# Two-layer encoder with window pooling, memory attention, causal attention and gated feed-forward

A Trainium2 kernel in raw Bass, and a series of changes to it. Each change is traced through the code, then its result is given.

Python code first builds one list, `steps`, and each engine then walks that list and emits its own part of every step, so each queue keeps the list's order. Weight panels arrive by DMA in the four slots of `RAW`; ScalarE writes the high part to `WH`, VectorE the remainder to `WL`, and TensorE adds three products per chunk into one half of `ACCP`, which VectorE empties, for the groups in `evac`. The `turn` transposes and norm sums are numbered jobs that alternate between the two halves of `MISC`; attention scores, numbered as units, take the same halves in pairs. Most finished tiles leave through stores on the GpSimd queue. Counting semaphores such as `lo_ready`, `hi_ready`, `panel_used`, `acc_free` and `misc_free` order the engines, also where several tensors share the same SBUF bytes.

## The inputs

The reference program's inputs, by name, type and shape:

~~~text
x_prompt: float32 [1, 512, 1024]
x_sample: float32 [1, 64, 1024]
state_pool: float32 [1, 1, 15, 512]
cache_fox_k: float32 [1, 256, 8, 64]
cache_fox_v: float32 [1, 256, 8, 64]
cache_fox_logf: float32 [1, 256, 8]
cache_mem_k: float32 [2, 1, 256, 4, 128]
cache_mem_v: float32 [2, 1, 256, 4, 128]
mem_prompt: float32 [1, 256, 1024]
g_mix: float32 [2, 1024]
w_in: float32 [2, 1024, 1024]
w_out: float32 [2, 1024, 1024]
q_norm_mem: float32 [2, 128]
g_mem: float32 [2, 1024]
w_mem_kv: float32 [2, 1024, 1024]
k_norm_mem: float32 [2, 128]
w_pool: float32 [1, 4, 128, 128]
pool_scale: float32 [1, 512]
q_norm_fox: float32 [1, 64]
g_kv: float32 [1024]
w_kv: float32 [1024, 1032]
k_norm_fox: float32 [64]
b_f: float32 [8]
g_ffn: float32 [2, 1024]
w_gu: float32 [2, 1024, 5632]
w_down: float32 [2, 2816, 1024]
~~~

## The kernel

This version passes the check below. Parts that the changes do not touch are left out, as marked.

~~~python
from contextlib import ExitStack
import numpy as np
import concourse.bass as bass
from concourse import mybir
F32 = mybir.dt.float32
F32R = mybir.dt.float32r
BF16 = mybir.dt.bfloat16
ACT = mybir.ActivationFunctionType
ALU = mybir.AluOpType
AX = mybir.AxisListType
P = 128
EPS = 1e-6
WINDOWS = (2, 4, 8, 16)
NEG = -1.0e38
RAW_SLOTS = 4
SPLIT_SLOTS = 2
def at(base, per=0, i=0):
    if isinstance(i, int) or per == 0:
        return base + (per * i if per else 0)
    return i * per + base
class Step:
    def __init__(self, kind=None, p=None, g=None, view=None, ncol=None, moving=None, evac=None, c=None,
                 first=None, xs=None, layer=None, s=None, buf=None, width=None, m=None, n=None, gain=None,
                 block=None, name=None, t=None, o=None, jobs=None, ys=None, y=None, mh=None, r=None,
                 which=None, nsub=None, final=None, body=None, z=None, rjob=None, j=None, att=None, u=None,
                 h=None, e=None, per=None, nq=None, nk=None, last=None, two=None, rows=None, units=None):
        self.kind = kind
        self.p = p
# ... lines 29 to 37 left out
        self.s = s
        self.buf = buf
        self.width = width
        self.m = m
        self.n = n
# ... lines 43 to 70 left out
def encoder_kernel(nc, ins, outs):
    x_prompt, x_sample = ins["x_prompt"], ins["x_sample"]
    D = x_prompt.shape[2]
    L = x_prompt.shape[1]
    LS = x_sample.shape[1]
    T = L + LS
    KC = D // P
    DEPTH = ins["w_in"].shape[0]
    FF = ins["w_down"].shape[1]
    FC = FF // P
    MT_TOK = ins["mem_prompt"].shape[1]
    MK = MT_TOK // P
    HIST = ins["state_pool"].shape[2]
    PAST = ins["cache_fox_k"].shape[1]
    PK = PAST // P
    FH = ins["cache_fox_k"].shape[2]
    FD = ins["cache_fox_k"].shape[3]
    W2 = D // 2
    HC = W2 // P
    HALF = T // 2
    TT = L // P
    NT = TT + 1
    assert L % P == 0 and LS == 64 and DEPTH == 2 and HC == 4 and FD == 64 and FC % 2 == 0
    assert TT == 4 and MK == 2 and PK == 2 and HALF <= 512
    SUB = [(FC + 3 - s) // 4 for s in range(4)]
    SUB0 = [sum(SUB[:s]) for s in range(4)]
    assert sum(SUB) == FC and max(SUB) <= KC
    steps = []
    count = {"panel": 0, "acc": 0, "job": 0, "sq": 0, "xs": 0, "ys": 0, "unit": 0, "normed": 0, "store": 0,
             "zero": 0, "win": 0, "r": 0, "h": 0, "rm": 0, "msq": 0, "pool": 0, "bank": 0}
    panel_shape = []
    units_before, sq_of_norm, branch_bank = {}, {}, {}
    def take(what, n=1):
        count[what] += n
        if what == "job":
            for m in range(count["job"] - n, count["job"]):
                units_before[m] = count["unit"]
        return count[what] - n
    def add(kind, **f):
        s = Step(kind=kind, **f)
        steps.append(s)
        return s
    def panel(view, nk, ncol=P):
        p = take("panel")
        panel_shape.append((nk, ncol))
        return p
    def group(view, ncol, moving, evac, **f):
        p = panel(view, KC, ncol)
        g = take("acc")
        add("group", p=p, g=g, view=view, ncol=ncol, moving=moving, **f)
        add("evac", p=p, g=g, evac=evac, **f)
        return g
    def square(buf, c, g, width):
        return add("square", s=take("sq"), buf=buf, c=c, g=g, width=width).s
    def norm(s, buf, c, gain, width, block):
        n = add("norm", s=s, m=take("job"), n=take("normed"), buf=buf, c=c, gain=gain,
                width=width, block=block, layer=layer).n
        sq_of_norm[n] = s
        return n
    def turn(name, **f):
        return add("turn", name=name, m=take("job"), **f).m
    def store(name, **f):
        return add("store", name=name, o=take("store"), **f).o
    def resid(layer, which, nsub, pbase):
        f = dict(units=count["unit"], layer=layer, which=which, nsub=nsub, p=pbase, g=take("acc", KC), o=count["store"],
                 final=layer == DEPTH - 1 and which == "down", body=4 if nsub == 1 else 2)
        if f["final"]:
            f.update(m=take("job", KC))
        else:
            f.update(xs=take("xs", KC), s=take("sq", KC), z=take("zero"), rjob=rjob[0])
        add("resid", **f)
    rjob = [0]
    marks = {}
    def colsof(w, n0, n1):
        return lambda: w[:, :, n0:n1]
# ... lines 146 to 151 left out
    def attend(layer, branches):
        twos = []
        def chunk(kind, tiles, c, pairs):
            bank = take("bank")
            for n, pair in enumerate(pairs):
                units = []
                for h, t in pair:
                    keys = MT_TOK if kind == "mem" else (P * (t + 1) if t < TT else PAST + LS)
                    per = 1 if kind == "mem" else 2
                    units.append(Step(kind="unit", att=kind, u=take("unit"), h=h, t=t, c=h // per, e=h % per, per=per,
                                      nq=P if t < TT else LS, nk=keys, layer=layer, j=bank))
                twos.append(Step(kind="two", rows=units, first=not twos, last=n == len(pairs) - 1, layer=layer,
                                 j=bank, c=c, t=tiles, att=kind))
            return bank
        for kind, heads in branches:
            base_c = HC if kind == "mem" else 0
            if kind == "mem":
                chunk(kind, TT, base_c, [[(h, TT), (h + 1, TT)] for h in heads if h % 2 == 0])
                for h in heads:
                    branch_bank[layer, base_c + h] = chunk(kind, 0, base_c + h, [[(h, t), (h, t + 1)] for t in range(0, TT, 2)])
            else:
                chunk(kind, TT, base_c, [[(h, TT), (h + 1, TT)] for h in heads if h % 2 == 0])
                for c in range(len(heads) // 2):
                    branch_bank[layer, c] = chunk(kind, 0, c, [[(2 * c, t), (2 * c + 1, t)] for t in range(TT)])
        before = dict(jobs=count["job"], s=count["sq"], g=count["acc"])
        lag = lambda n, by: twos[n - by] if 0 <= n - by < len(twos) else None
        for n in range(len(twos) + 4):
            new, scaled, turned, valued, closed = (lag(n, by) for by in range(5))
            if closed and closed.last:
                add("branch_hi", two=closed)
            if new:
                add("scores", two=new, m=before["jobs"], s=before["s"], g=before["g"])
            if closed and closed.last:
                add("branch_lo", two=closed)
            if scaled:
                add("scale_probs", two=scaled)
            for e in range(2):
                if new:
                    add("exp", r=new.rows[e])
                if turned:
                    add("turn_probs", r=turned.rows[e], first=turned.first and e == 0, g=before["g"])
            if valued:
                add("values", two=valued, g=before["g"])
    xsq_of = {}
    for layer in range(DEPTH):
        fill, pend = [], []
        def spread(n):
            for _ in range(min(n, len(fill))):
                fill.pop(0)()
        def normed_head(kind, c, g, width, then=None):
            def squares(turn_):
                s = square(kind, c, g, width)
                norms.append(lambda: norm(s, kind, c, kind, width, kind in ("fq", "fk")))
                if then is not None:
                    thens.append(then)
            return squares
        def step_group(n, make):
            make()
            for z in [z for z in pend if z[0] <= n and z[2] != "sq"]:
                pend.remove(z)
                z[1](n)
            while norms:
                done = norms.pop(0)()
                if thens:
                    f = thens.pop(0)
                    if f is not None:
                        pend.append((n + 1, f(done), "turn"))
            for z in [z for z in pend if z[0] <= n + 1 and z[2] == "sq"][:1]:
                pend.remove(z)
                z[1](n + 1)
        norms, thens = [], []
        if layer == 0:
# ... lines 224 to 226 left out
            for c in range(KC):
                if c in (0, KC // 2):
                    add("first_panel", p=c // (KC // 2))
                add("split_x0", c=c, xs=take("xs"))
            for c in range(KC):
                square("x0", c, None, T)
            xsq_of[0] = count["sq"]
        add("load_mem", layer=layer, p=count["panel"])
        def mem_split(c):
            return lambda: add("mem_split", layer=layer, c=c, s=take("msq"), jobs=marks["memt", layer])
        now = 0
        order = [c for k in range(HC) for c in ((HC - 1 - k, HC + k) if layer == 0 else (HC + k, k))]
        for n, c in enumerate(order):
            kind = "q" if c >= HC else ("u" if layer == 0 else "fq")
            def make(n=n, c=c, kind=kind):
                g = group(colsof(w_in[layer], c * P, (c + 1) * P), P, "x", kind, c=c % HC,
                          first=n == 0, xs=layer * 2 * KC, layer=layer)
                if n == 0:
                    rjob[0] = take("job")
                    steps.insert(len(steps) - 1, Step(kind="r", m=rjob[0], r=take("r"), s=xsq_of[layer], layer=layer))
                    marks["r"] = steps[-2] if layer == 0 else None
                if n == 1:
                    steps[-2].r = marks["r"]
                if kind == "u":
                    def windows(turn_):
                        pn = take("pool")
                        add("windows", c=c, n=pn, g=count["acc"], o=take("win", c + 4))
                        def product_(turn_):
                            add("pool", c=c, m=take("job"), y=take("ys"), n=pn)
                        pend.append((turn_ + 1, product_, "pool"))
                    pend.append((n + 1, windows, "win"))
                else:
                    pend.append((n + 2, normed_head(kind, c % HC, g, T, None), "sq"))
            step_group(now, make)
            now += 1
            if n == 1 and layer == 0:
                marks["hist"] = turn("hist")
            if n == 1:
                for t in range(MK):
                    turn("mem", t=t, layer=layer)
                marks["memt", layer] = count["job"]
                fill += [mem_split(c_) for c_ in range(KC)]
                fill.append(lambda: add("load_caches", layer=layer, m=marks["memt", layer], mh=(layer + 1) * KC))
                fill.append(lambda: add("rm", m=take("job"), r=take("rm")))
                if layer == 1:
                    fill += [lambda c_=c_: add("split_kv", c=c_, ys=take("ys")) for c_ in range(KC)]
            if n >= 1:
                spread(2 if layer == 0 else 3)
        for c in range(2 * HC):
            kind = "mk" if c < HC else "mv"
            def make(c=c, kind=kind):
                g = group(colsof(w_mem[layer], c * P, (c + 1) * P), P, "m", kind, c=c % HC,
                          first=c == 0, xs=layer * KC, layer=layer)
                if kind == "mk":
                    pend.append((now + 1, normed_head("mk", c, g, MT_TOK,
                                                      lambda n_: lambda turn_: turn("mk", c=c, n=n_, layer=layer)), "sq"))
                else:
                    pend.append((now + 1, lambda turn_: turn("mv", c=c % HC, g=g, layer=layer), "turn"))
            step_group(now, make)
            now += 1
            spread(1)
        if layer == 0:
            assert not fill
            turn("state")
            store("state", m=count["job"])
            turn("cmk", layer=layer)
            while pend:
                step_group(now, lambda: None)
                now += 1
            store("mem", layer=layer, m=count["job"])
        else:
            for c in [2 * HC] + list(range(2 * HC)):
                kind = "fk" if c < HC else ("fv" if c < 2 * HC else "gate")
                ncol = P if c < 2 * HC else FH
                def make(c=c, kind=kind, ncol=ncol):
                    spread(len(fill))
                    g = group(colsof(w_kv, c * P, c * P + ncol), ncol, "y", kind, c=c % HC,
                              first=kind == "gate", xs=0, layer=layer)
                    def stored(n_):
                        def turned(turn_):
                            m = turn("fk", c=c, n=n_)
                            store("fk", c=c, m=m)
                        return turned
                    if kind == "fk":
                        pend.append((now + 1, normed_head("fk", c, g, T, stored), "sq"))
                    elif kind == "fv":
                        pend.append((now + 1, lambda turn_: turn("fv", c=c % HC, g=g), "turn"))
                    else:
                        def gates(turn_):
                            turn("gate", g=g)
                            add("log_sigmoid", m=count["job"])
                            store("logf")
                            turn("cfk")
                            turn("cmk", layer=layer)
                            pend.append((turn_ + 2, lambda t_: add("cumsum", m=take("job")), "cumsum"))
                        pend.append((now + 1, gates, "turn"))
                step_group(now, make)
                now += 1
                if c == 1:
                    store("mem", layer=layer, m=count["job"])
            while pend:
                step_group(now, lambda: None)
                now += 1
            store("fv", m=count["job"])
        attend(layer, [("mem", range(HC))] if layer == 0 else [("mem", range(HC)), ("fox", range(FH))])
        p = count["panel"]
        for n in range(KC):
            panel(None, KC)
        resid(layer, "out", 1, p)
        p = count["panel"]
        for n in range(2 * FC):
            panel(None, KC)
        add("up", layer=layer, p=p, g=take("acc", 2 * FC), j=take("h", FC), xs=layer * 2 * KC + KC,
            m=take("job"), r=take("r"), s=count["sq"])
        rjob[0] = count["job"] - 1
        p = count["panel"]
        for n in range(KC):
            for s in range(4):
                panel(None, SUB[s])
        resid(layer, "down", 4, p)
        xsq_of[layer + 1] = count["sq"]
    NPANEL = count["panel"]
    GATE_STEPS = 8
    F_STEPS = 7
    DVE_CONSTS = 6 + sum(w - 1 for w in WINDOWS)
    base = 16640
    ctx = ExitStack()
    with ctx:
        def place(name, shape, dt, offset):
            return nc.alloc_sbuf_tensor_at(name, shape, dt, offset=offset)
        XB = KC * T * 4
# ... lines 358 to 365 left out
        X = place("X", [P, KC, T], F32, o_x)
        XH = place("XH", [P, KC, T], F32R, o_xh)
        XL = place("XL", [P, KC, T], F32R, o_xh + XB)
        HH = place("HH", [P, FC, T], F32R, o_hh)
        HL = place("HL", [P, FC, T], F32R, o_hl)
        RAW = place("RAW", [P, RAW_SLOTS, KC, P], F32, o_raw)
        WH = place("WH", [P, SPLIT_SLOTS, KC, P], F32R, o_wh)
        WL = place("WL", [P, SPLIT_SLOTS, KC, P], F32R, o_wl)
        top = [o_e]
        def small(name, shape, dt):
            size = 2 if dt == BF16 else 4
            for n in shape[1:]:
                size *= n
            size = (size + 31) // 32 * 32
            t = place(name, shape, dt, top[0])
            top[0] += size
            assert top[0] <= 229344, name
            return t
        R = small("R", [P, T], F32)
        RM = small("RM", [P, MT_TOK], F32)
        SQ = small("SQ", [P, 2, T], F32)
        ACC = small("ACC", [P, T], F32)
        TG = small("TG", [P, T], F32)
        TU = small("TU", [P, T], F32)
        TGU = [TG, TU]
        MSQ = [slice(0, MT_TOK), slice(MT_TOK, 2 * MT_TOK)]
        IDENT = small("IDENT", [P, P], F32)
        ONES = small("ONES", [P, P], F32)
        BLK = small("BLK", [P, P], F32)
        IDB = small("IDB", [P, P], BF16)
        MASK = small("MASK", [P, P], BF16)
        NVEC = 8 * 7 + 4 + HC + 2
        VROW = small("VROW", [NVEC, P], F32)
        VEC = small("VEC", [P, NVEC], F32)
        GQ = small("GQ", [P, 4], F32)
        BF = small("BF", [FH, 1], F32)
        EPSC = small("EPSC", [P, 2], F32)
        INVC = small("INVC", [P, HC, 16], F32)
        STAT = small("STAT", [P, 3, 4], F32)
        FP = small("FP", [96, L + PAST + LS], BF16)
        NFP = small("NFP", [96, L + PAST + LS], BF16)
        CL = small("CL", [P, PK, FH], F32)
        G_MIX, G_FFN, G_KV, G_MEM = 0, 16, 32, 40
        QN_M, KN_M, PSC, QN_F, KN_F = 56, 58, 60, 64, 65
# ... lines 410 to 412 left out
        MB = KC * MT_TOK * 4
        MH = place("MH", [P, KC, MT_TOK], F32R, a0)
        ML = place("ML", [P, KC, MT_TOK], F32R, b0)
        MTR = place("MTR", [P, KC, MT_TOK], F32, a0 + MB)
        MRAW = place("MRAW", [P, MK, D], F32, b0 + MB)
        UW = HIST + L + HIST + LS
        U = place("U", [P, HC, UW], F32, a0 + 2 * MB)
        FQ = place("FQ", [P, HC, T], F32, a0 + 2 * MB)
        o_l3 = a0 + 2 * MB + HC * UW * 4
        L3 = place("L3", [P, NT + PK, 96], F32, o_l3)
        WP = place("WP", [P, HC, P], F32, o_l3)
        TRI = place("TRI", [P, L], F32, o_l3 + (NT + PK) * 96 * 4)
        assert o_l3 + (NT + PK) * 96 * 4 + L * 4 <= o_hl
        ZQ = place("ZQ", [P, HC, T], F32, b0 + 2 * MB)
        o_cfv = b0 + 2 * MB + HC * T * 4
        CFV = place("CFV", [P, PK, W2], F32, o_cfv)
        HRAW = place("HRAW", [HIST, W2], F32, o_cfv)
        SEL = place("SEL", [96, FH, P], BF16, o_cfv + PK * W2 * 4)
        assert o_cfv + PK * W2 * 4 + FH * P * 2 <= o_raw
        PR = place("PR", [P, 6, 512], F32, a0)
        FT = place("FT", [96, L + PAST + LS], F32, a0)
        PT = place("PT", [P, 4, 512], F32, b0)
        STG = [place("STG0", [P, NT, P], F32, b0 + MB + 4096), place("STG1", [P, NT, P], F32, a0 + MB + 4096)]
        CMK = place("CMK", [P, MK, W2], F32, a0 + MB)
        CFK = place("CFK", [P, PK, W2], F32, a0 + MB + 4096)
        PST = place("PST", [HIST, 2, W2], F32, a0 + MB + 4096)
        CMV = place("CMV", [P, MK, W2], F32, b0 + MB)
        XR = place("XR", [P, TT, D], F32, o_hh)
        XRS = place("XRS", [LS, D], F32, o_hl)
        FK = place("FK", [P, HC, T], F32, c0)
        PW = place("PW", [P, 2, UW], F32, o_hl + XB // 2)
        o_vt = c0 + HC * T * 4
        VT = place("VT", [P, NT, W2], F32, o_vt)
        MKTOK = place("MKTOK", [P, MK, W2], F32, o_vt)
        PD = place("PD", [P, 2, T], F32, o_hh + XB // 2)
        o_c1 = o_vt + NT * W2 * 4
        CFKT = place("CFKT", [P, HC, PAST], F32, o_c1)
        MKT = place("MKT", [P, HC, MT_TOK], F32, o_c1 + 4096)
        MV = place("MV", [P, MK, W2], F32, o_c1 + 8192)
        CMKT = place("CMKT", [P, HC, MT_TOK], F32, o_c1 + 12288)
        YST = [place(f"YST{k}", [P, NT, P], F32, c0 + k * NT * P * 4) for k in range(2)]
        assert o_c1 + 16384 <= o_hh
        LG = small("LG", [P, 6, NT, FH], F32)
        ACCP = ctx.enter_context(nc.psum_tensor("ACCP", [P, 2, 2, 512], F32))
        MISC = ctx.enter_context(nc.psum_tensor("MISC", [P, 2, 2, 512], F32))
        def sem(name):
            return ctx.enter_context(nc.semaphore(name))
# ... lines 460 to 494 left out
        def halves(w):
            return [(0, w)] if w <= 512 and w != T else [(0, HALF), (HALF, T)]
        def moving_of(kind):
            return {"x": (XH, XL, xl_ready, T), "y": (HH, HL, yl_ready, T),
                    "m": (MH, ML, ml_ready, MT_TOK)}[kind]
        def scores_bank(r):
            return MISC[0:r.nq, (r.u // 2) % 2, r.u % 2]
        def turned_bank(r, g):
            return ACCP[:, g % 2, r.u % 2]
        def values_bank(j, layer):
            return ACCP[:, (attend_g[layer] + 1) % 2, j % 2]
        attend_g = {s.two.layer: s.g for s in steps if s.kind == "scores"}
        BUF = {"q": ZQ, "fq": FQ, "mk": MKT, "fk": FK}
        def r_scale(act, a, m, r):
            for k, (lo, hi) in enumerate(halves(T)):
                a.activation(R[:, lo:hi], MISC[:, m % 2, k, 0:hi - lo], ACT.Ln, bias=EPSC[:, 0:1], scale=1.0 / D)\
                    .then_inc(misc_free if k else ln_done, 1)
            act.wait_ge(misc_free, m + 1)
            a.activation(R[:], R[:], ACT.Exp, scale=-0.5).then_inc(r_ready, 1)
        def evac(s, dve, v):
            dve.wait_ge(panel_used, s.p + 1)
            ps = ACCP[:, s.g % 2]
            if s.evac in ("mk", "mv"):
                dve.wait_ge(rm_ready, s.layer + 1)
                dst = MKT[:, s.c] if s.evac == "mk" else TGU[s.c % 2][:, 0:MT_TOK]
                v.tensor_tensor(dst, ps[:, 0, 0:MT_TOK], RM[:], ALU.mult).then_inc(acc_free, 1)
                return
            dve.wait_ge(r_ready, 2 * s.layer + 1)
            if s.evac == "u":
                for dst, b, lo, hi, r0 in ((HIST, 0, 0, HALF, 0), (HIST + HALF, 1, 0, L - HALF, HALF),
                                           (2 * HIST + L, 1, L - HALF, HALF, L)):
                    v.tensor_tensor(U[:, s.c, dst:dst + hi - lo], ps[:, b, lo:hi], R[:, r0:r0 + hi - lo], ALU.mult)\
                        .then_inc(acc_free if r0 == L else half_taken, 1)
                return
            if s.evac == "gate":
                for b, (lo, hi) in enumerate(halves(T)):
                    v.tensor_tensor(TG[0:FH, lo:hi], ps[0:FH, b, 0:hi - lo], R[0:FH, lo:hi], ALU.mult).then_inc(f_evac, 1)
                dve.wait_ge(f_evac, 2)
                dve.wait_ge(clf_loaded, 32)
                v.tensor_scalar(TG[0:FH], TG[0:FH], BF[:, 0:1], None, ALU.add).then_inc(acc_free, 1)
                return
            dst = {"q": ZQ[:, s.c], "fq": FQ[:, s.c], "fk": FK[:, s.c], "fv": TGU[s.c % 2][:]}[s.evac]
            for b, (lo, hi) in enumerate(halves(T)):
                v.tensor_tensor(dst[:, lo:hi], ps[:, b, 0:hi - lo], R[:, lo:hi], ALU.mult)\
                    .then_inc(acc_free if b else half_taken, 1)
        def windows(s, dve, v):
            w = WINDOWS[s.c]
            done = s.o
            dve.wait_ge(acc_free, s.g)
            dve.wait_ge(misc_free, marks["hist"] + 1)
            dve.wait_ge(pads_ready, 1)
            dve.wait_ge(consts_dve, DVE_CONSTS)
            sums = U[:, s.c]
            for n in range(s.c + 1):
                lo = 2 ** (n + 1) - 1
                if done:
                    dve.wait_ge(window_done, done)
                v.tensor_tensor(PW[:, n % 2, lo:UW], sums[:, lo:UW], sums[:, lo - 2 ** n:UW - 2 ** n], ALU.add).then_inc(window_done, 1)
                done += 1
                sums = PW[:, n % 2]
            if s.n >= 2:
                dve.wait_ge(yl_pooled, s.n - 1)
            dve.wait_ge(window_done, done)
            d, u = PD[:, s.n % 2], U[:, s.c]
            q0, s0 = HIST, 2 * HIST + L
            v.scalar_tensor_tensor(d[:, w - 1:L], sums[:, q0 + w - 1:q0 + L], 1.0 / w, u[:, q0 + w - 1:q0 + L], ALU.mult, ALU.subtract).then_inc(window_done, 1)
            v.scalar_tensor_tensor(d[:, L:T], sums[:, s0:s0 + LS], 1.0 / w, u[:, s0:s0 + LS], ALU.mult, ALU.subtract).then_inc(window_done, 1)
            v.tensor_tensor(d[:, 0:w - 1], sums[:, q0:q0 + w - 1], INVC[:, s.c, 0:w - 1], ALU.mult).then_inc(window_done, 1)
            dve.wait_ge(window_done, done + 3)
            v.tensor_tensor(d[:, 0:w - 1], d[:, 0:w - 1], u[:, q0:q0 + w - 1], ALU.subtract).then_inc(pooled_in, 1)
        def pool(s, dve, v):
            dve.wait_ge(yh_ready, s.y + 1)
            dve.wait_ge(misc_free, s.m + 1)
            v.tensor_tensor(HL[:, s.c], PD[:, s.n % 2], HH[:, s.c], ALU.subtract).then_inc(yl_pooled, 1)
        def scale_probs(two, dve, v):
            u, nq = two.rows[0].u, two.rows[0].nq
            dve.wait_ge(probs_ready, u + 2)
            v.reciprocal(STAT[0:nq, 2, u % 4:u % 4 + 2], STAT[0:nq, 1, u % 4:u % 4 + 2]).then_inc(recip_ready, 1)
            dve.wait_ge(recip_ready, u // 2 + 1)
            for r in two.rows:
                pr = PR[0:nq, r.u % 6, 0:r.nk]
                v.tensor_scalar(pr, pr, STAT[0:nq, 2, r.u % 4:r.u % 4 + 1], None, ALU.mult).then_inc(probs_normed, 1)
        VECTORS = [(G_MIX, G_MIX + 16, ins["g_mix"].rearrange("l (k p) -> (l k) p", p=P)),
                   (G_FFN, G_FFN + 16, ins["g_ffn"].rearrange("l (k p) -> (l k) p", p=P)),
# ... lines 579 to 584 left out
            def load(p, src, per=0, i=0):
                nk, ncol = panel_shape[p]
                src = src if not callable(src) else src()
                if p >= RAW_SLOTS:
                    sp.wait_ge(lo_ready, at(p - RAW_SLOTS + 1, per, i))
                sp.dma_start(RAW[:, p % RAW_SLOTS, 0:nk, 0:ncol], src).then_inc(raw_loaded[p % RAW_SLOTS], 16)
# ... lines 591 to 641 left out
            def out(dst, src, stored):
                gp.dma_start(dst, src).then_inc(stored, 16)
# ... lines 644 to 708 left out
        def _(act):
# ... lines 710 to 712 left out
            def split_hi(q, per=0, i=0):
                if q >= NPANEL:
                    return
                nk, ncol = panel_shape[q]
                act.wait_ge(raw_loaded[q % RAW_SLOTS], at(16 * (q // RAW_SLOTS + 1), 4 * per, i))
                if q >= SPLIT_SLOTS:
                    act.wait_ge(panel_used, at(q - SPLIT_SLOTS + 1, per, i))
                a.activation(WH[:, q % SPLIT_SLOTS, 0:nk, 0:ncol], RAW[:, q % RAW_SLOTS, 0:nk, 0:ncol],
                             ACT.Copy).then_inc(hi_ready, 1)
            a.preload_act_table_set("natural_log_exp_and_others")
            for s in steps:
# ... lines 724 to 771 left out
                elif s.kind == "square":
# ... lines 773 to 778 left out
                    if s.s >= 2:
                        act.wait_ge(sq_free, s.s - 1)
                    a.activation(SQ[:, s.s % 2, 0:s.width], src, ACT.Square).then_inc(sq_ready, 1)
                elif s.kind == "split_x0":
                    act.wait_ge(misc_free, NT + 1)
# ... lines 784 to 801 left out
                elif s.kind == "norm":
                    act.wait_ge(misc_done, s.m + 1)
                    n = FD if s.block else P
                    hv = halves(s.width)
                    for k, (lo, hi) in enumerate(hv):
                        a.activation(SQ[:, s.s % 2, lo:hi], MISC[:, s.m % 2, k, 0:hi - lo], ACT.Ln, bias=EPSC[:, 0:1], scale=1.0 / n)\
                            .then_inc(misc_free if k == len(hv) - 1 else ln_done, 1)
                    act.wait_ge(misc_free, s.m + 1)
                    a.activation(SQ[:, s.s % 2, 0:s.width], SQ[:, s.s % 2, 0:s.width], ACT.Exp, scale=-0.5).then_inc(inv_ready, 1)
                elif s.kind == "pool":
                    act.wait_ge(misc_done, s.m + 1)
                    scale = VEC[:, PSC + s.c:PSC + s.c + 1]
# ... lines 814 to 865 left out
                    def take_y(k, turn_, i, s=s):
                        act.wait_ge(misc_done, at(s.m + turn_ + 1, s.body, i))
                        if turn_ >= 0:
                            if not isinstance(i, int) or i or turn_ > 1:
                                act.wait_ge(y_stored[k], at(32 * (turn_ // 2), 32, i))
                        elif not isinstance(i, int) or i > 1:
                            act.wait_ge(y_stored[k], at(-32, 32, i))
                        ps = MISC[:, (s.m + turn_) % 2]
                        a.activation(YST[k][:, 0:TT], ps[:, 0].rearrange("p (t c) -> p t c", c=P), ACT.Copy).then_inc(ln_done, 1)
                        a.activation(YST[k][0:LS, TT], ps[0:LS, 1, 0:P], ACT.Copy).then_inc(misc_free, 1)
# ... lines 876 to 928 left out
        def _(dve):
# ... lines 930 to 940 left out
            v.memset(U[:, :, 0:HIST], 0.0).then_inc(pads_ready, 1)
            def split_lo(q, per=0, i=0):
                if q >= NPANEL:
                    return
                nk, ncol = panel_shape[q]
                dve.wait_ge(hi_ready, at(q + 1, per, i))
                v.tensor_tensor(WL[:, q % SPLIT_SLOTS, 0:nk, 0:ncol], RAW[:, q % RAW_SLOTS, 0:nk, 0:ncol],
                                WH[:, q % SPLIT_SLOTS, 0:nk, 0:ncol], ALU.subtract).then_inc(lo_ready, 1)
            def split_lo_x(dst, x, gain, hi):
                return v.scalar_tensor_tensor(dst, x, gain, hi, ALU.mult, ALU.subtract)
            def sum_squares(q, width, first, acc, per=0, i=0):
                dve.wait_ge(sq_ready, at(q + 1, per, i))
                if first:
                    return v.tensor_copy(acc, SQ[:, q % 2, 0:width]).then_inc(sq_free, 1)
                dve.wait_ge(sq_free, at(q, per, i))
                return v.tensor_tensor(acc, acc, SQ[:, q % 2, 0:width], ALU.add).then_inc(sq_free, 1)
            for s in steps:
                if s.kind == "first_panel":
                    split_lo(s.p)
                elif s.kind == "square" and s.g is None:
                    sum_squares(s.s, T, s.c == 0, ACC[:])
                elif s.kind == "split_x0":
                    dve.wait_ge(xh_ready, s.xs + 1)
                    split_lo_x(XL[:, s.c], X[:, s.c], VEC[:, G_MIX + s.c:G_MIX + s.c + 1], XH[:, s.c]).then_inc(xl_ready, 1)
                elif s.kind == "split_kv":
                    dve.wait_ge(yh_ready, s.ys + 1)
                    split_lo_x(HL[:, s.c], X[:, s.c], VEC[:, G_KV + s.c:G_KV + s.c + 1], HH[:, s.c]).then_inc(yl_ready, 1)
                elif s.kind == "mem_split":
                    dve.wait_ge(msq_ready, s.s + 1)
                    if s.c == 0:
                        v.tensor_copy(TG[:, 0:MT_TOK], TU[:, MSQ[s.s % 2]]).then_inc(msq_free, 1)
                    else:
# ... lines 973 to 975 left out
                    vv = G_MEM + KC * s.layer + s.c
                    split_lo_x(ML[:, s.c], MTR[:, s.c], VEC[:, vv:vv + 1], MH[:, s.c]).then_inc(ml_ready, 1)
                elif s.kind == "norm":
                    dve.wait_ge(inv_ready, s.n + 1)
                    gain = {"q": GQ[:, s.layer:s.layer + 1], "fq": GQ[:, 2:3],
                            "mk": VEC[:, KN_M + s.layer:KN_M + s.layer + 1], "fk": VEC[:, KN_F:KN_F + 1]}[s.gain]
                    b = BUF[s.buf][:, s.c]
                    if s.n == 0:
                        dve.wait_ge(gate_act, 2)
                    v.scalar_tensor_tensor(b, b, gain, SQ[:, s.s % 2, 0:s.width], ALU.mult, ALU.mult).then_inc(sq_free, 1)
                elif s.kind == "evac":
                    evac(s, dve, v)
                    split_lo(s.p + 2)
                elif s.kind == "windows":
                    windows(s, dve, v)
                elif s.kind == "pool":
                    pool(s, dve, v)
                elif s.kind == "log_sigmoid":
                    dve.wait_ge(misc_free, s.m)
                    y = LG[:, 1]
                    v.scalar_tensor_tensor(LG[:, 2], y, -1.0, y, ALU.mult, ALU.max).then_inc(gate_steps, 1)
                    dve.wait_ge(gate_act, 3)
                    v.tensor_scalar(LG[:, 4], LG[:, 3], 1.0, None, ALU.add).then_inc(gate_steps, 1)
                    dve.wait_ge(gate_steps, 2)
                    v.scalar_tensor_tensor(LG[:, 3], LG[:, 4], -1.0, LG[:, 3], ALU.add, ALU.subtract).then_inc(gate_steps, 1)
# ... lines 1001 to 1014 left out
                elif s.kind == "cumsum":
                    dve.wait_ge(misc_free, s.m + 1)
                    n = [0]
                    def link(ins):
                        n[0] += 1
                        ins.then_inc(f_steps, 1)
                        dve.wait_ge(f_steps, n[0])
# ... lines 1022 to 1026 left out
                    link(v.tensor_copy(FP[64:96], FT[64:96]))
                    link(v.tensor_scalar(NFP[:], FP[:], -1.0, None, ALU.mult))
                    assert n[0] == F_STEPS
                elif s.kind == "scores":
                    for r in s.two.rows:
# ... lines 1032 to 1035 left out
                        v.tensor_reduce(STAT[0:r.nq, 0, r.u % 4:r.u % 4 + 1], scores_bank(r)[:, 0:r.nk],
                                        AX.X, ALU.max, negate=True).then_inc(max_ready, 1)
                elif s.kind == "scale_probs":
                    scale_probs(s.two, dve, v)
                elif s.kind == "branch_lo":
                    two = s.two
# ... lines 1042 to 1048 left out
                elif s.kind == "resid":
                    gain = (G_FFN + KC * s.layer) if s.which == "out" else (G_MIX + KC)
                    def body(i, last, s=s, gain=gain):
                        nb, ns = s.body, s.nsub
                        for k in range(nb):
                            for q in range(ns):
                                if last:
                                    split_lo(s.p + (nb * i + k) * ns + q + 2)
                                else:
                                    split_lo(s.p + k * ns + q + 2, nb * ns, i)
                            n = i * nb + k
                            dve.wait_ge(panel_used, at(s.p + (k + 1) * ns, nb * ns, i))
# ... lines 1061 to 1080 left out
                elif s.kind == "up":
                    def up_body(i, first, last, s=s):
                        for k in range(4):
                            if last:
                                split_lo(s.p + 4 * i + k + 2)
                            else:
                                split_lo(s.p + k + 2, 4, i)
                            if first and k == 0:
                                dve.wait_ge(r_ready, s.r + 1)
# ... lines 1090 to 1106 left out
        def _(pe):
            t = nc.tensor
            def product(p, g, nk, ncol, hi, lo, width, k0, first, last, per=0, i=0, ready=None, r=None, order=None):
                pe.wait_ge(lo_ready, at(p + 1, per, i))
                q = p % SPLIT_SLOTS
                hv = halves(width)
                order = order or range(nk)
                for at_, k in enumerate(order):
                    if r is not None and at_ == nk - 2:
                        sum_of_squares(r)
                    if ready is not None:
                        pe.wait_ge(*ready[k])
                    for n, (w, m) in enumerate(((WH, hi), (WH, lo), (WL, hi))):
# ... lines 1120 to 1124 left out
            def misc_ready(m, per=0, i=0):
                if m >= 2 or per:
                    pe.wait_ge(misc_free, at(m - 1, per, i))
                if units_before.get(m, 0):
                    pe.wait_ge(probs_ready, units_before[m])
                    pe.wait_ge(pt_ready, units_before[m])
            def turn_blocks(m, blocks):
                for k, (dst, src, n) in enumerate(blocks):
                    last = t.transpose(dst, src, IDENT[0:n, 0:n])
                last.then_inc(misc_done, 1)
            def sums(m, mat, src, width):
                hv = halves(width)
                for k, (lo, hi) in enumerate(hv):
                    last = t.matmul(MISC[:, m % 2, k, 0:hi - lo], mat[:], src[:, lo:hi], start=True, stop=True)
                last.then_inc(misc_done, 1)
            def sum_of_squares(s):
                misc_ready(s.m)
                pe.wait_ge(sq_free, s.s)
                sums(s.m, ONES, ACC, T)
            pe.wait_ge(consts, 6)
            pe.wait_ge(consts_dve, DVE_CONSTS)
            for s in steps:
# ... lines 1147 to 1152 left out
                elif s.kind == "turn":
# ... lines 1154 to 1169 left out
                    elif s.name == "mk":
                        pe.wait_ge(sq_free, sq_of_norm[s.n] + 1)
                        turn_blocks(s.m, [(ps[:, 0, k * P:(k + 1) * P], MKT[:, s.c, k * P:(k + 1) * P], P) for k in range(MK)])
                    elif s.name == "mv":
# ... lines 1174 to 1189 left out
                    elif s.name in ("fk", "fv"):
                        if s.name == "fk":
                            pe.wait_ge(sq_free, sq_of_norm[s.n] + 1)
                            src = FK[:, s.c]
                        else:
# ... lines 1195 to 1227 left out
                elif s.kind == "scores":
# ... lines 1229 to 1241 left out
                    else:
# ... lines 1243 to 1253 left out
                        for r in two.rows:
                            S = scores_bank(r)
# ... lines 1256 to 1275 left out
                    def tiles_of(r):
                        if r.att == "mem":
                            vt = MV if r.t < TT else CMV
                            return [(vt[:, k, r.h * P:(r.h + 1) * P], P) for k in range(MK)]
                        cols = slice(r.h * FD, (r.h + 1) * FD)
                        if r.t < TT:
                            return [(VT[:, k, cols], P) for k in range(r.t + 1)]
                        return [(CFV[:, k, cols], P) for k in range(PK)] + [(VT[0:LS, TT, cols], LS)]
                    def value(r, k, n_tiles):
                        rows = slice(0, P) if r.att == "mem" else slice(r.e * FD, (r.e + 1) * FD)
                        vk, n = tiles_of(r)[k]
                        c0_ = r.t * P if r.t < TT else r.c * LS
                        return t.matmul(values_bank(two.j, two.layer)[rows, c0_:c0_ + r.nq], vk,
                                        PT[0:n, r.u % 4, k * P:k * P + r.nq], start=k == 0, stop=k == n_tiles - 1)
# ... lines 1290 to 1307 left out
                    def y_turn(k, turn_, i, s=s):
                        m = s.m + turn_
                        misc_ready(m, s.body, i)
                        pe.wait_ge(acc_free, at(s.g + turn_ + 1, s.body, i))
                        ps = MISC[:, m % 2]
                        turn_blocks(m, [(ps[:, 0, b * P:(b + 1) * P], TGU[k][:, b * P:(b + 1) * P], P) for b in range(TT)]
                                    + [(ps[0:LS, 1, 0:P], TGU[k][:, L:T], P)])
# ... lines 1315 to 1335 left out
                    def up_body(i, first, s=s):
                        for k in range(4):
                            pe.wait_ge(acc_free, at(s.g + k - 1, 4, i))
                            product(s.p + k, s.g + k, KC, P, XH, XL, T, 0, True, True, 4, i,
                                    [(xl_ready, s.xs + c + 1) for c in range(KC)] if first and k == 0 else None)
                            if first and k == 0:
                                misc_ready(s.m)
                                pe.wait_ge(sq_free, s.s)
                                sums(s.m, ONES, ACC, T)
# ... lines 1345 to 1347 left out
_INS = ["x_prompt", "x_sample", "state_pool", "cache_fox_k", "cache_fox_v", "cache_fox_logf", "cache_mem_k",
        "cache_mem_v", "mem_prompt", "g_mix", "w_in", "w_out", "q_norm_mem", "g_mem", "w_mem_kv", "k_norm_mem",
        "w_pool", "pool_scale", "q_norm_fox", "g_kv", "w_kv", "k_norm_fox", "b_f", "g_ffn", "w_gu", "w_down"]
def kernel(**inputs):
    import concourse.bacc as bacc
    from concourse.bass_utils import run_bass_kernel_spmd
    B, L, D = inputs["x_prompt"].shape
    DB, LS, _ = inputs["x_sample"].shape
    NA, _, HIST, PW = inputs["state_pool"].shape
    _, _, FH, FD = inputs["cache_fox_k"].shape
    DEPTH, _, M, MHEADS, MD = inputs["cache_mem_k"].shape
# ... lines 1359 to 1367 left out
    for name in _INS:
        a = np.ascontiguousarray(inputs[name])
        arrays[f"in_{name}"] = a
        ins[name] = nc.dram_tensor(f"in_{name}", a.shape, mybir.dt.from_np(a.dtype), kind="ExternalInput").ap()
    outs = {name: nc.dram_tensor(f"out_{name}", shape, F32, kind="ExternalOutput").ap() for name, shape in shapes.items()}
# ... lines 1373 to 1376 left out
~~~

## The check

Each version is built for the chip and then run in the instruction-level simulator with its race detector on. The run must end, and the outputs must be finite and agree with the reference within bounds. A version can fail by a data race (a PSUM bank conflict among them), a semaphore race, a deadlock, NaN or inf, wrong values, a read of memory that it has not written, or a refusal by the build. The simulator fills memory that was never written with NaN and refuses most reads of bytes that still belong to an earlier tile.

## Change 1, to the kernel above

~~~diff
--- before.py
+++ after.py
@@ -179,12 +179,12 @@
             new, scaled, turned, valued, closed = (lag(n, by) for by in range(5))
             if closed and closed.last:
                 add("branch_hi", two=closed)
+            if scaled:
+                add("scale_probs", two=scaled)
             if new:
                 add("scores", two=new, m=before["jobs"], s=before["s"], g=before["g"])
             if closed and closed.last:
                 add("branch_lo", two=closed)
-            if scaled:
-                add("scale_probs", two=scaled)
             for e in range(2):
                 if new:
                     add("exp", r=new.rows[e])
@@ -272,7 +272,7 @@
                     fill += [lambda c_=c_: add("split_kv", c=c_, ys=take("ys")) for c_ in range(KC)]
             if n >= 1:
                 spread(2 if layer == 0 else 3)
-        for c in range(2 * HC):
+        for c in [c_ for k in range(HC) for c_ in (k, HC + k)]:
             kind = "mk" if c < HC else "mv"
             def make(c=c, kind=kind):
                 g = group(colsof(w_mem[layer], c * P, (c + 1) * P), P, "m", kind, c=c % HC,
@@ -295,7 +295,7 @@
                 now += 1
             store("mem", layer=layer, m=count["job"])
         else:
-            for c in [2 * HC] + list(range(2 * HC)):
+            for c in [2 * HC] + [c_ for k in range(HC) for c_ in (k, HC + k)]:
                 kind = "fk" if c < HC else ("fv" if c < 2 * HC else "gate")
                 ncol = P if c < 2 * HC else FH
                 def make(c=c, kind=kind, ncol=ncol):
@@ -957,6 +957,8 @@
             for s in steps:
                 if s.kind == "first_panel":
                     split_lo(s.p)
+                elif s.kind == "group":
+                    split_lo(s.p + 2)
                 elif s.kind == "square" and s.g is None:
                     sum_squares(s.s, T, s.c == 0, ACC[:])
                 elif s.kind == "split_x0":
@@ -985,7 +987,6 @@
                     v.scalar_tensor_tensor(b, b, gain, SQ[:, s.s % 2, 0:s.width], ALU.mult, ALU.mult).then_inc(sq_free, 1)
                 elif s.kind == "evac":
                     evac(s, dve, v)
-                    split_lo(s.p + 2)
                 elif s.kind == "windows":
                     windows(s, dve, v)
                 elif s.kind == "pool":
~~~

The change queues scale_probs ahead of scores, interleaves the mk/mv and fk/fv groups, and issues split_lo(s.p + 2) at the group step instead of after evac. Two things are to be checked: whether split_lo overwrites a WL slot only after product has finished reading it, and whether store("mem"), still queued at c == 1, reads MKTOK before an fv turn writes VT at the same address.

`split_lo(q)` writes `WL[:, q % SPLIT_SLOTS]` only after `hi_ready` reaches q + 1. ScalarE adds that increment in `split_hi(q)`, which first waits for `panel_used` at q - 1. With q = s.p + 2 that is s.p + 1, the count `evac` itself awaits, so panel s.p, the slot's previous user, is consumed. WL is safe.

`VT` and `MKTOK` both lie at `o_vt`, so fv0's evacuation into VT is held until the layer 1 store("mem") has read MKTOK. Gate, fk0, fv0 and fk1 run at turns 16 to 19. At turn 18 fv0's turn and then fk0's turn become pending for 19. Turn 19 emits fv0's turn (job m), fk0's turn (job m + 1) and store("fk"); only afterwards does `c == 1` add store("mem").

ScalarE stops at fv0 for the mem store, with `misc_free` at m. GpSimd stops at store("fk"), which needs m + 2. The Trainium skill ("DMA: Bandwidth & Descriptors") places a DMA's wait on the issuing sequencer, so the mem store behind it is never issued. The circle is closed: deadlock.

Verdict: it deadlocks.

Result: the version deadlocked.

~~~text
DeadlockException: Deadlock detected!
simulate(): machine quiescent with 10 timeline(s) still parked — deadlock:
  Core 0: ACT waits for PL, PL waits for ACT.
  The program has branches, so an instruction said to be still to come may never run.
  Core 0: ACT is stuck at I-1555 (Activation, kernel.py:766): mem_stored (Sem149) is 32 and must be >= 64. PL I-525 (DMACopy, kernel.py:643) would add 16, but comes 2 instructions after I-522, where PL is stuck; 1 more instruction would add to it.
  Core 0: PL is stuck at I-522 (DMACopy, kernel.py:643): misc_free (Sem109) is 63 and must be >= 65. ACT I-1556 (Activation, kernel.py:767) would add 1, but comes 1 instruction after I-1555, where ACT is stuck; 19 more instructions would add to it.
[cut]
~~~

## Change 2, to the kernel above

~~~diff
--- before.py
+++ after.py
@@ -295,7 +295,7 @@
                 now += 1
             store("mem", layer=layer, m=count["job"])
         else:
-            for c in [2 * HC] + list(range(2 * HC)):
+            for c in [2 * HC] + [c_ for k in range(HC) for c_ in (k, HC + k)]:
                 kind = "fk" if c < HC else ("fv" if c < 2 * HC else "gate")
                 ncol = P if c < 2 * HC else FH
                 def make(c=c, kind=kind, ncol=ncol):
~~~

The change interleaves the layer 1 fk and fv groups after the gate group, leaving the store("mem") condition at c == 1. Two things are to be checked: whether store("mem") has read MKTOK before the first fv turn writes VT at the same address, and whether the gate turn has read TG before the first fv evac writes TGU[0].

`VT` and `MKTOK` are both placed at `o_vt`, so fv0's evacuation into VT must be held for the layer 1 store("mem"). Turn 16 is the gate, 17 fk0, 18 fv0, 19 fk1. At 18, `make()` queues fv0's turn for 19, and the loop over `norms` then queues fk0's turn for 19. So turn 19 emits fv0's turn as job m, fk0's turn as job m + 1, then store("fk"). store("mem") follows, since `c == 1` is tested after `step_group` returns.

ScalarE waits at job m for the mem store, and `misc_free` stays at m. GpSimd waits at store("fk") for m + 2, with the mem store queued behind it. Neither can move.

The gate's turn reads `TG`. At turn 17 log_sigmoid takes `m=count["job"]`, one past the gate's job, and `dve.wait_ge(misc_free, s.m)` holds VectorE until that job is evacuated. fv0's evac into `TGU[0]` comes at turn 18 on the same queue, so TG is read in time. The deadlock stands at the mem store.

Verdict: it deadlocks.

Result: the version deadlocked.

~~~text
DeadlockException: Deadlock detected!
simulate(): machine quiescent with 11 timeline(s) still parked — deadlock:
  Core 0: ACT waits for PL, PL waits for ACT.
  The program has branches, so an instruction said to be still to come may never run.
  Core 0: ACT is stuck at I-1555 (Activation, kernel.py:766): mem_stored (Sem149) is 32 and must be >= 64. PL I-525 (DMACopy, kernel.py:643) would add 16, but comes 2 instructions after I-522, where PL is stuck; 1 more instruction would add to it.
  Core 0: PL is stuck at I-522 (DMACopy, kernel.py:643): misc_free (Sem109) is 63 and must be >= 65. ACT I-1556 (Activation, kernel.py:767) would add 1, but comes 1 instruction after I-1555, where ACT is stuck; 19 more instructions would add to it.
[cut]
~~~

## Change 3, to the kernel above

~~~diff
--- before.py
+++ after.py
@@ -272,7 +272,7 @@
                     fill += [lambda c_=c_: add("split_kv", c=c_, ys=take("ys")) for c_ in range(KC)]
             if n >= 1:
                 spread(2 if layer == 0 else 3)
-        for c in range(2 * HC):
+        for c in [c_ for k in range(HC) for c_ in (k, HC + k)]:
             kind = "mk" if c < HC else "mv"
             def make(c=c, kind=kind):
                 g = group(colsof(w_mem[layer], c * P, (c + 1) * P), P, "m", kind, c=c % HC,
@@ -295,7 +295,7 @@
                 now += 1
             store("mem", layer=layer, m=count["job"])
         else:
-            for c in [2 * HC] + list(range(2 * HC)):
+            for c in [2 * HC] + [c_ for k in range(HC) for c_ in (k, HC + k)]:
                 kind = "fk" if c < HC else ("fv" if c < 2 * HC else "gate")
                 ncol = P if c < 2 * HC else FH
                 def make(c=c, kind=kind, ncol=ncol):
@@ -322,7 +322,7 @@
                         pend.append((now + 1, gates, "turn"))
                 step_group(now, make)
                 now += 1
-                if c == 1:
+                if c == HC:
                     store("mem", layer=layer, m=count["job"])
             while pend:
                 step_group(now, lambda: None)
@@ -985,7 +985,6 @@
                     v.scalar_tensor_tensor(b, b, gain, SQ[:, s.s % 2, 0:s.width], ALU.mult, ALU.mult).then_inc(sq_free, 1)
                 elif s.kind == "evac":
                     evac(s, dve, v)
-                    split_lo(s.p + 2)
                 elif s.kind == "windows":
                     windows(s, dve, v)
                 elif s.kind == "pool":
~~~

The change interleaves the mk/mv and fk/fv groups, queues the layer 1 store("mem") at c == HC, and removes split_lo(s.p + 2) from the evac branch. Two things are to be checked: whether store("mem") has read MKTOK before an fv turn writes VT at the same address, and whether every group panel still gets its WL half and the lo_ready increment that product awaits.

Gate, fk0 and fv0 run at turns 16, 17 and 18. `c == HC` is fv0's own group, so store("mem") is added at the end of turn 18, while fv0's turn and fk0's turn with its store are pending for 19. The last mk and mv turns were emitted at 16. The `m=count["job"]` of the mem store covers only jobs emitted by then, and none of them writes VT, so MKTOK can be read first.

The two first_panel steps split panels 0 and 1, which takes `lo_ready` to 2. Panel 2 got its WL half from the deleted line, when panel 0's evac called `split_lo(s.p + 2)`. The calls in `resid` and `up_body` belong to steps behind all of layer 0's groups.

TensorE reaches `product` for panel 2 and waits for `lo_ready` at 3, so `panel_used` stays at 2. VectorE's evac of panel 2 waits for `panel_used` at 3 and never gets to `resid`. ScalarE's `split_hi(4)` also needs 3, and SP's `load` of panel 6 needs `lo_ready` at 3. The kernel deadlocks at its third panel.

Verdict: it deadlocks.

Result: the version deadlocked.

~~~text
DeadlockException: Deadlock detected!
simulate(): machine quiescent with 45 timeline(s) still parked — deadlock:
  core 0 I-139: parked on SemWait { wait: SyncWait { sync_type: semaphore, id: 105, ant_name: Some("lo_ready"), wait_mode: sem_ge_imm, wait_value: Some(3), wait_reg: None }, receive_overhead_ns: 0 }
  core 0 I-2558: parked on SemWait { wait: SyncWait { sync_type: semaphore, id: 106, ant_name: Some("panel_used"), wait_mode: sem_ge_imm, wait_value: Some(3), wait_reg: None }, receive_overhead_ns: 11 }
  core 0 I-4521: parked on DeviceAcquire { device: Engine { engine: PE, component: WAIT_STAGE }, role: OTHER, parts: DeviceParts { mask: 65535, mode: 0 } }
[cut]
~~~

## Change 4, to the kernel above

~~~diff
--- before.py
+++ after.py
@@ -179,12 +179,12 @@
             new, scaled, turned, valued, closed = (lag(n, by) for by in range(5))
             if closed and closed.last:
                 add("branch_hi", two=closed)
+            if scaled:
+                add("scale_probs", two=scaled)
             if new:
                 add("scores", two=new, m=before["jobs"], s=before["s"], g=before["g"])
             if closed and closed.last:
                 add("branch_lo", two=closed)
-            if scaled:
-                add("scale_probs", two=scaled)
             for e in range(2):
                 if new:
                     add("exp", r=new.rows[e])
@@ -272,7 +272,7 @@
                     fill += [lambda c_=c_: add("split_kv", c=c_, ys=take("ys")) for c_ in range(KC)]
             if n >= 1:
                 spread(2 if layer == 0 else 3)
-        for c in range(2 * HC):
+        for c in [c_ for k in range(HC) for c_ in (k, HC + k)]:
             kind = "mk" if c < HC else "mv"
             def make(c=c, kind=kind):
                 g = group(colsof(w_mem[layer], c * P, (c + 1) * P), P, "m", kind, c=c % HC,
@@ -295,7 +295,7 @@
                 now += 1
             store("mem", layer=layer, m=count["job"])
         else:
-            for c in [2 * HC] + list(range(2 * HC)):
+            for c in [2 * HC] + [c_ for k in range(HC) for c_ in (k, HC + k)]:
                 kind = "fk" if c < HC else ("fv" if c < 2 * HC else "gate")
                 ncol = P if c < 2 * HC else FH
                 def make(c=c, kind=kind, ncol=ncol):
@@ -322,7 +322,7 @@
                         pend.append((now + 1, gates, "turn"))
                 step_group(now, make)
                 now += 1
-                if c == 1:
+                if c == HC:
                     store("mem", layer=layer, m=count["job"])
             while pend:
                 step_group(now, lambda: None)
@@ -957,6 +957,8 @@
             for s in steps:
                 if s.kind == "first_panel":
                     split_lo(s.p)
+                elif s.kind == "group":
+                    split_lo(s.p + 2)
                 elif s.kind == "square" and s.g is None:
                     sum_squares(s.s, T, s.c == 0, ACC[:])
                 elif s.kind == "split_x0":
@@ -985,7 +987,6 @@
                     v.scalar_tensor_tensor(b, b, gain, SQ[:, s.s % 2, 0:s.width], ALU.mult, ALU.mult).then_inc(sq_free, 1)
                 elif s.kind == "evac":
                     evac(s, dve, v)
-                    split_lo(s.p + 2)
                 elif s.kind == "windows":
                     windows(s, dve, v)
                 elif s.kind == "pool":
~~~

The change queues scale_probs ahead of scores, interleaves mk/mv and fk/fv groups, queues the layer 1 store("mem") at c == HC, and issues split_lo(s.p + 2) at the group step. Two things are to be checked: whether store("mem") has read MKTOK before an fv turn writes VT over it, and whether split_lo, now ahead of evac, overwrites a WL slot only after product has read it.

Gate, fk0 and fv0 are turns 16, 17 and 18, and `c == HC` adds store("mem") as turn 18 ends. fv0's turn and fk0's turn with store("fk") are pending for 19. On GpSimd the mem store therefore precedes store("fk"), and its `m=count["job"]` covers no job that writes `VT`; the last mk and mv turns came at 16. MKTOK is read without waiting on anything behind it. fv0's evac writes `TGU[0]`, the gate's `TG`, at turn 18; log_sigmoid, emitted at 17, first holds VectorE until the gate's job is evacuated.

`split_lo(p + 2)` waits for `hi_ready` at p + 3, and ScalarE's `split_hi(p + 2)` waits for `panel_used` at p + 1. So product p has finished with slot p % 2 before either half is rewritten. That wait needs no evac p: the load of panel p + 2 needs `lo_ready` at p - 1, product p needs p + 1, and its half of `ACCP` was emptied two groups back. All of this is earlier on VectorE's queue.

scale_probs awaits exps queued one pass earlier and uses `STAT` columns u % 4 and the next; the new maxima go to the other two. Its earlier place disturbs nothing.

Verdict: it passes the check.

Result: the version passed the check.
